# A change to a kernel

A Trainium2 kernel in raw Bass. Each change is traced through the code before it is run; then its result is given, and at the end why.

## The inputs

From the reference program:

~~~python
D_MODEL = 1024
BATCH = 1
SEQ = 1024
DEPTH = 2
GLA_HEADS = 4
GLA_DV = D_MODEL // 8
GLA_DK = GLA_DV // 2
GLA_LOWRANK = 16
GLA_TAU = 16.0
GLA_CHUNK = 64
DIFF_HEADS = 4
DIFF_DV = D_MODEL // 8
DIFF_DQK = DIFF_DV // 2
Q_BLOCK = 128
REL_BUCKETS = 32
REL_MAX_DIST = 128
MIX_WIDTH = GLA_HEADS * GLA_DV + DIFF_HEADS * DIFF_DV
D_FF = -(-8 * D_MODEL // (3 * 256)) * 256
RMS_EPS = 1e-6
IN_SIZES = [
    GLA_HEADS * GLA_DK,
    GLA_HEADS * GLA_DK,
    GLA_HEADS * GLA_DV,
    GLA_HEADS * GLA_DV,
    GLA_LOWRANK,
    DIFF_HEADS * 2 * DIFF_DQK,
    DIFF_HEADS * 2 * DIFF_DQK,
    DIFF_HEADS * DIFF_DV,
]
IN_WIDTH = sum(IN_SIZES)
IN_SPLITS = [int(s) for s in np.cumsum(IN_SIZES)[:-1]]
kernel_name = "hymba_gla_diffattn_t5bias_sandwich_adaln"
_drawn_inputs = setup_inputs
def setup_inputs(seed: int = 0) -> dict:
    key = jax.random.key(seed)
    ks = jax.random.split(key, 16)
    f32 = jnp.float32
    nrm = lambda k, shape, s: jax.random.normal(k, shape, f32) * s
    return {
        "x": nrm(ks[0], (BATCH, SEQ, D_MODEL), 1.0),
        "c": nrm(ks[1], (BATCH, D_MODEL), 1.0),
        "w_mod": nrm(ks[2], (DEPTH, D_MODEL, 6 * D_MODEL), 0.5 * D_MODEL ** -0.5),
        "b_mod": nrm(ks[3], (DEPTH, 6 * D_MODEL), 0.02),
        "norm_gains": 1.0 + nrm(ks[4], (DEPTH, 4, D_MODEL), 0.05),
        "w_in": nrm(ks[5], (DEPTH, D_MODEL, IN_WIDTH), D_MODEL ** -0.5),
        "w_gla_gate": nrm(ks[6], (DEPTH, GLA_LOWRANK, GLA_HEADS * GLA_DK), GLA_LOWRANK ** -0.5),
        "b_gla_gate": nrm(ks[7], (DEPTH, GLA_HEADS * GLA_DK), 0.1),
        "gla_norm": 1.0 + nrm(ks[8], (DEPTH, GLA_DV), 0.05),
        "diff_lambda": nrm(ks[9], (DEPTH, 4, DIFF_DQK), 0.1),
        "diff_norm": 1.0 + nrm(ks[10], (DEPTH, DIFF_DV), 0.05),
        "rel_bias": nrm(ks[11], (REL_BUCKETS, DIFF_HEADS), 0.5),
        "w_out": nrm(ks[12], (DEPTH, MIX_WIDTH, D_MODEL), MIX_WIDTH ** -0.5),
        "w_gate_up": nrm(ks[13], (DEPTH, D_MODEL, 2 * D_FF), D_MODEL ** -0.5),
        "w_down": nrm(ks[14], (DEPTH, D_FF, D_MODEL), D_FF ** -0.5),
    }
def setup_inputs(seed=0):
    import zlib
    import numpy as np
    out = dict(_drawn_inputs(seed))
    spreads = {}
    factors = {'b_gla_gate': 3.736, 'gla_norm': 4.142, 'diff_lambda': 4.811, 'diff_norm': 3.144}
    for name, (base, spread) in spreads.items():
        noise = np.random.default_rng([zlib.crc32(name.encode()), seed]).standard_normal(out[name].shape)
        drawn = base * np.exp(spread * noise) if base else spread * noise
        out[name] = __import__('jax').numpy.asarray(drawn.astype(out[name].dtype))
    for name, factor in factors.items():
        out[name] = (out[name] * factor).astype(out[name].dtype)
    return out
~~~

## The kernel

This version passes the check below. Parts that the changes do not touch are left out, as marked.

~~~python
import math
import numpy as np
import concourse.bass as bass
from concourse import mybir
from contextlib import ExitStack
F32 = mybir.dt.float32
F32R = mybir.dt.float32r
ACT = mybir.ActivationFunctionType
ALU = mybir.AluOpType
AX = mybir.AxisListType
D = 1024
S = 1024
L = 2
P = 128
KT = D // P
NT = S // P
HALF = 512
LOW = 16
DK = 64
DV = 128
CH = 64
HEADS = 4
# ... lines 23 to 32 left out
N_COL = N_GV + 4
N_OUT = N_COL + 16
N_FF = N_OUT + KT
N_DOWN = N_FF + 2 * JT
GROUPS = ((0, 1, 2), (3, 4, 5), (6, 7))
# ... lines 38 to 44 left out
RAW_USES = [sum(raw_of(s) == r for s in range(DSTEPS)) for r in range(3)]
P_A, P_B, P_G = 0, 8, 16
P_GN, P_DN, P_LAM, P_BG, NPAR = 48, 49, 50, 51, 53
R_BM, R_GAIN, R_REST, NKEPT = 0, MODS, MODS + 4 * KT, MODS + 4 * KT + 5
MOD1 = 2 * KT
MOD2 = MODS - MOD1
MRING = 4
ACCS = MODS // KT
# ... lines 53 to 62 stand in the diff
        sum(p) for p in STEPS[h][:b]) + (STEPS[h][b][0] if part else 0)
def halves_ended(h, b):
    a = steps_before(h, b, 0)
    return range(a // 8, (a + sum(STEPS[h][b])) // 8)
Y_PAIR = ((0, 1, 2, 3, 0, 1, 0, 1), (0, 1, 2, 3, 0, 1, 2, 3))
T_PAIR = ((2, 2, 2, 0, 1, 0, 2, 3), (2, 2, 3, 2, 3, 2, 3, 2))
T_AFTER = ((2, 2, 2, 4, 5, 4, 6, 7), (2, 2, 3, 2, 3, 2, 3, 2))
VK = 4
C_ID, C_MASK, C_LAM = 0, P, 2 * P
# ... lines 72 to 84 left out
    for at in range(3 * P - 1):
# ... lines 86 to 95 left out
def build(nc, x, c, w_mod, b_mod, gains, w_in, w_gate, b_gate, gla_norm, lam_w, diff_norm,
          rel_bias, w_out, w_gu, w_down, consts, onehot, skew, gates, out):
    ctx = ExitStack()
    with ctx:
        floor = -(-nc.sbuf_base // 32) * 32
        where = {"top": floor}
        def sb(name, shape, dt=F32, over=None, skip=0):
            if over is None:
                at = where[name] = where["top"]
                where["top"] += -(-math.prod(shape[1:]) // 8) * 32
            else:
                at = where[over] + 4 * skip
            return nc.alloc_sbuf_tensor_at(name, shape, dt, offset=at)
        def sem(name):
            return ctx.enter_context(nc.semaphore(name))
        hT = sb("hT", [P, 2, KT, S], F32R)
        wsp = sb("wsp", [P, 2, 2, SLOT], F32R)
        raw = sb("raw", [P, 2, SLOT])
        F = sb("F", [P, JT * S])
# ... lines 115 to 118 left out
        cur = sb("cur", [P, NPAR])
        gaT = sb("gaT", [LOW, 2, S], F32R)
        asp = sb("asp", [P, 2 * S], F32R, over="gaT")
        vtmp = sb("vtmp", [P, S], over="gaT")
# ... lines 123 to 130 left out
        ps = ctx.enter_context(nc.psum_tensor("ps", [P, 8, 512], F32))
        ident = cst[:, C_ID:C_ID + P]
        gmask = cst[:, C_MASK:C_MASK + P]
        Fq, Fgv, Fsr, Fgq, Fgk, Flg = 0, 8192, 12288, 16384, 18432, 20480
        Fk, Fv = (4096, 6144), (5120, 7168)
        Fp, Fat = 16384, 20480
# ... lines 137 to 161 left out
        def aslot(g, k, z):
            w = P * len(GROUPS[g])
            at = (2 * (k % 2) + z) * 3 * P if g < 2 else (2 * (k % 4) + z) * 2 * P
# ... lines 165 to 220 left out
        s_gv, s_gr = sem("s_gv"), sem("s_gr")
        s_fh, s_fe = sem("s_fh"), sem("s_fe")
        s_vt, s_ve, s_sr = sem("s_vt"), sem("s_ve"), sem("s_sr")
        s_gz = sem("s_gz")
        s_gs0 = sem("s_gs0")
        s_gsc, s_gD, s_gE, s_gC = sem("s_gsc"), sem("s_gD"), sem("s_gE"), sem("s_gC")
# ... lines 227 to 233 stand in the diff
        s_ex, s_rc, s_co, s_ad = sem("s_ex"), sem("s_rc"), sem("s_co"), sem("s_ad")
        s_at, s_ate, s_pv = sem("s_at"), sem("s_ate"), sem("s_pv")
        s_asq, s_ams, s_ars, s_on = sem("s_asq"), sem("s_ams"), sem("s_ars"), sem("s_on")
# ... lines 237 to 256 left out
        def own_share(m):
            if m < 3 or m > 14:
                return range(0)
            at = 0 if m == 3 else 2 + 3 * (m - 4) if m < 12 else 26 + 2 * (m - 12)
# ... lines 261 to 263 left out
        def evacuated(l, f, hf=1):
            return l * 24 + (f + 1 if f < NT else NT + 2 * (f - NT) + hf + 1)
# ... lines 266 to 275 left out
        def wait_y(eng, l, c, t):
            if c == 0 and t == 2:
                eng.wait_ge(s_pe, l * SLOTS + N_OUT + KT + CREDIT)
            elif c == 0:
                eng.wait_ge(s_y, l * 12 + (t + 1 if t < 2 else t))
            elif t in (2, 5, 7):
                eng.wait_ge(s_pe, l * SLOTS + N_DOWN + JT * (t // 3 + 1) + CREDIT)
            else:
                eng.wait_ge(s_y, l * 12 + 7 + t - t // 3 + 1)
# ... lines 285 to 291 stand in the diff
        @block.sync
        def _(sp):
            sp.dma_start(cst[:], consts).then_inc(s_cst, 16)
            at = 0
            for src in (gains.rearrange("l i (k p) -> (l i k) p", p=P), gla_norm, diff_norm,
                        b_gate.rearrange("l (k p) -> (l k) p", p=P),
                        c.rearrange("b (k p) -> (b k) p", p=P)):
                n = src.shape[0]
                sp.dma_start(rows_in[at:at + n, 0:P], src).then_inc(s_small, 16)
                at += n
# ... lines 302 to 320 left out
            for l in range(0, L):
                def load(g, r, dst, src):
                    sp.wait_ge(s_lo, g + 1)
                    apart(sp)
                    sp.dma_start(dst, src).then_inc(s_raw[r], 16)
# ... lines 326 to 386 left out
        def _(pool):
            def load_x(src, pairs):
                for i in pairs:
                    apart(pool)
                    pool.dma_start(F[:, 2048 * i:2048 * i + 2048].rearrange("p (t d) -> p t d", t=2),
                                   src[:, 2 * i:2 * i + 2, :]).then_inc(s_xl[i], 16)
# ... lines 393 to 409 left out
            def fetch(l, c, t):
# ... lines 411 to 414 left out
                src = xi if l == 0 and c == 0 else xv
                pool.dma_start(xt[t % 3], src[:, t, :]).then_inc(s_xr[t % 3], 16)
# ... lines 417 to 419 left out
            for l in range(0, L):
# ... lines 421 to 425 left out
                src = bass.AP(tensor=skew.tensor, offset=skew.offset + P - 1,
# ... lines 427 to 493 left out
        def _(act):
            def hi(l, n, np_=P, w=SLOT):
# ... lines 496 to 498 left out
                nc.scalar.activation(wsp[0:np_, r, 0, 0:w], raw[0:np_, r, 0:w],
                                     ACT.Copy).then_inc(s_hi, 1)
            def hi_ff(l, i, q):
# ... lines 502 to 505 left out
                nc.scalar.activation(wsp[:, r, 0, :], raw[:, r, :], ACT.Copy).then_inc(s_hi, 1)
            def pair(r):
                return ps[:, 2 * r:2 * r + 2, :].rearrange("p a b -> p (a b)")
# ... lines 509 to 512 left out
            for l in range(0, L):
# ... lines 514 to 538 left out
                def norm_hi(c, t):
# ... lines 540 to 543 left out
                    if c:
                        to = to.rearrange("p (a b) n -> p a b n", b=2)
                        src = as_k(vt[c][t % 2], c)
                    else:
                        src = kn(vt[c][t % 2])
                    nc.scalar.activation(to, src, ACT.Copy).then_inc(s_hh, 1)
# ... lines 550 to 563 left out
                def hT_hi(c0, t):
# ... lines 565 to 579 left out
                    nc.scalar.activation(hT[:, 0, :, t * P:t * P + P],
                                         F[:, Fv4 + D * (t % 4):Fv4 + D * (t % 4) + D]
                                         .rearrange("p (k n) -> p k n", k=KT),
                                         ACT.Copy).then_inc(s_hh, 1)
# ... lines 584 to 587 left out
                nc.scalar.activation(gaT[:, 0, :], pair(0)[0:LOW], ACT.Copy).then_inc(s_gah, 1)
                for n, dst in ((N_GK0, Fgk), (N_WG, None), (N_GK1, Fgk + S), (N_GQ0, Fgq),
# ... lines 590 to 592 left out
                    if dst is not None:
                        b = {N_GK0: 1, N_GK1: 0, N_GQ0: 1, N_GQ1: 0}[n]
                        nc.scalar.activation(F[:, dst:dst + S], pair(b), ACT.Copy).then_inc(s_tev, 1)
# ... lines 596 to 618 left out
                def column_to(f, a, b):
# ... lines 620 to 622 left out
                    o = {"gr": Fsr + S * h, "q": Fq + S * h, "k": Fk[h % 2]}[kind]
                    return F[:, o + a:o + b]
                def column_scale(f):
                    return DK ** -0.5 if COLUMNS[f][0] == "q" else 1.0
                def column_out(f):
# ... lines 628 to 630 left out
                    nc.scalar.activation(column_to(f, 0, S), pair(f % 2), ACT.Copy,
                                         scale=column_scale(f)).then_inc(s_fe, 1)
                def half_out(f, hf):
# ... lines 634 to 642 stand in the diff
                    act.wait_ge(s_fe, evacuated(l, h))
                    o = F[:, Fsr + S * h:Fsr + S * h + S]
                    nc.scalar.activation(o, o, ACT.Silu).then_inc(s_gr, 1)
                def gla_square(t):
                    act.wait_ge(s_gO, l * NT + t + 1)
                    nc.scalar.activation(Wsq, ps[:, 7, :], ACT.Square).then_inc(s_gsq, 1)
# ... lines 649 to 658 left out
                gate_silu(2)
                gate_silu(3)
# ... lines 661 to 676 stand in the diff
                    seen = groups_before(b - 1) if b >= 1 else groups_before(NT - 1) - groups_before(NT)
                    act.wait_ge(s_at, 1 + g0 + (seen if b or h else 0))
                    act.wait_ge(s_mx, u0 + u + 1)
                    at = Fp + 2048 * (b % 2) + 1024 * m
                    nc.scalar.activation(F[:, at:at + n], pair(1 + m)[:, 0:n], ACT.Exp,
                                         bias=ast[:, A_NM + u:A_NM + u + 1],
                                         accum_out=ast[:, A_R + u:A_R + u + 1]
                                         ).then_inc(s_ex, 1)
                def hi_out(k):
# ... lines 686 to 692 stand in the diff
                        act.wait_ge(s_ol, 1 + l * 8 + HEADS)
# ... lines 694 to 738 stand in the diff
                    act.wait_ge(s_asq, 1 + b0 + b)
                    nc.scalar.activation(Wj, ps[:, 7, 0:DV], ACT.Square,
                                         accum_out=Wf[0][:, h * NT + b:h * NT + b + 1]
                                         ).then_inc(s_asq, 1)
                    nc.scalar.activation(F[:, Fq + h * S + b * DV:Fq + h * S + b * DV + DV],
                                         ps[:, 7, 0:DV], ACT.Copy).then_inc(s_on, 1)
                exps(0, 0, 0)
                exps(0, 0, 1)
# ... lines 747 to 760 stand in the diff
                y_square(0, 2, s_xss, y0(0) + 1)
                x_square(0, 1, s_yss, y0(2) + 1)
# ... lines 763 to 793 left out
                def hi_down(s):
# ... lines 795 to 797 left out
                    nc.scalar.activation(wdown(s, 0), raw_down(s, 4, 2), ACT.Copy).then_inc(s_hi, 1)
                def hi_act(s):
# ... lines 800 to 805 left out
                    nc.scalar.activation(aslot(g, k, 0), acts[:, k, c0:c0 + P * len(GROUPS[g])],
                                         ACT.Copy).then_inc(s_ah, 1)
                for i in range(0, JT // 2):
                    for jj in range(2):
# ... lines 810 to 818 left out
                        nc.scalar.activation(W[:, 1024 + 1024 * jj:2048 + 1024 * jj],
                                             pair(2 * jj), ACT.Silu).then_inc(s_f1, 1)
# ... lines 821 to 869 left out
        def _(dve):
            v = nc.vector
            def pair(r):
                return ps[:, 2 * r:2 * r + 2, :].rearrange("p a b -> p (a b)")
# ... lines 874 to 894 left out
            v.tensor_copy(cols[:, P:P + L * MODS], ps[:, 1, P:P + L * MODS]).then_inc(s_cols, 1)
# ... lines 896 to 940 left out
            for l in range(0, L):
# ... lines 942 to 1011 left out
                def gla_gates(t):
                    at = l * NT + t
# ... lines 1014 to 1020 left out
                    dve.wait_ge(s_gsc, at + 1)
                    dve.wait_ge(s_gE, 1 + at)
# ... lines 1023 to 1029 left out
                    dve.wait_ge(s_gE, 1 + at + 1)
# ... lines 1031 to 1038 left out
                    v.tensor_tensor(a2(Wkd), k, a2(We[2]), ALU.mult).then_inc(s_gC, 1)
# ... lines 1040 to 1046 left out
                def gla_tile(t):
                    at = l * NT + t
                    dve.wait_ge(s_gA, at + 1)
                    v.tensor_copy(Wkn, ps[:, 4, 0:256])
                    v.tensor_tensor(Wam.rearrange("p (h n) -> p h n", h=HEADS),
                                    ps[:, 5, :].rearrange("p (h n) -> p h n", h=HEADS),
                                    gmask.unsqueeze(1).to_broadcast([P, HEADS, P]),
                                    ALU.mult).then_inc(s_gd, 1)
                    dve.wait_ge(s_gU, at + 1)
                    for e in range(2):
                        for p in range(2):
                            src, dst = Ws[2 * (t % 2) + e], Ws[(2 * (t % 2) + e + 1) % 4]
# ... lines 1059 to 1062 left out
                        last.then_inc(s_gS, 1)
                        dve.wait_ge(s_gS, at * 2 + (e + 1))
                    if t + 1 < NT:
                        gla_gates(t + 1)
                    dve.wait_ge(s_gsq, at + 1)
                    v.tensor_reduce(st[:, S_GSS:S_GSS + 4], Wsq.rearrange("p (h n) -> p h n", h=4),
                                    AX.X, ALU.add).then_inc(s_gss, 1)
                    dve.wait_ge(s_gss, at + 1)
                    v.tensor_scalar(st[:, S_GMS:S_GMS + 4], st[:, S_GSS:S_GSS + 4], 1.0 / DV, EPS,
                                    ALU.mult, ALU.add).then_inc(s_gms, 1)
                    lo_sums(N_COL + t + 2)
                    dve.wait_ge(s_grs, at + 1)
                    o = F[:, Fgv + 512 * t:Fgv + 512 * t + 512]
                    v.tensor_tensor(o.rearrange("p (h n) -> p h n", h=HEADS),
                                    ps[:, 7, :].rearrange("p (h n) -> p h n", h=HEADS),
                                    st[:, S_GRS:S_GRS + HEADS].unsqueeze(2)
                                    .to_broadcast([P, HEADS, DV]), ALU.mult).then_inc(s_gG, 1)
# ... lines 1080 to 1082 left out
                for t in range(NT):
# ... lines 1084 to 1087 left out
                    v.tensor_copy(F[:, Fgv + 512 * t:Fgv + 512 * t + 512], ps[:, t, :]
                                  ).then_inc(s_gv, 1)
                lo_sums(N_GV + 5)
                for t in range(NT):
# ... lines 1092 to 1116 stand in the diff
                    at, n = l * 64 + h * 16 + 2 * b + m, (b + 1) * P
                    w = min(n, NEAR)
                    dve.wait_ge(s_qk, 1 + at + 1)
                    near = pair(1 + m)[:, n - w:n]
                    o = h * NEAR + NEAR - w
                    v.tensor_tensor(near, near, bias[:, o:o + w], ALU.add).then_inc(s_ba, 1)
                    dve.wait_ge(s_ba, at + 1)
                    v.tensor_reduce(ast[:, A_NM + 2 * b + m:A_NM + 2 * b + m + 1],
                                    pair(1 + m)[:, 0:n], AX.X, ALU.max, negate=True
                                    ).then_inc(s_mx, 1)
                def combine(h, b):
# ... lines 1128 to 1134 left out
                    v.tensor_scalar(ast[:, A_CO + b:A_CO + b + 1], ast[:, A_R + i:A_R + i + 1],
                                    ast[:, A_RI + i + 1:A_RI + i + 2], cur[:, P_LAM:P_LAM + 1],
                                    ALU.mult, ALU.mult).then_inc(s_co, 1)
# ... lines 1138 to 1140 left out
                    v.scalar_tensor_tensor(p0, p1, ast[:, A_CO + b:A_CO + b + 1], p0,
                                           ALU.mult, ALU.add).then_inc(s_ad, 1)
                def head_mean(h):
                    a = slice(NT * h, NT * h + NT)
                    at = (l * HEADS + h) * 4
                    dve.wait_ge(s_on, 1 + l * 32 + 8 * h + 8)
                    dve.wait_ge(s_ad, l * 32 + 8 * h + 8)
                    v.reciprocal(Wf[2][:, a], Wf[1][:, a]).then_inc(s_fin, 1)
                    dve.wait_ge(s_fin, at + 1)
                    v.tensor_tensor(Wf[3][:, a], Wf[0][:, a], Wf[2][:, a], ALU.mult).then_inc(s_fin, 1)
                    dve.wait_ge(s_fin, at + 2)
                    v.tensor_tensor(Wf[3][:, a], Wf[3][:, a], Wf[2][:, a], ALU.mult).then_inc(s_fin, 1)
                    dve.wait_ge(s_fin, at + 3)
                    v.tensor_scalar(Wf[4][:, a], Wf[3][:, a], 1.0 / DV, EPS, ALU.mult, ALU.add
                                    ).then_inc(s_ams, 1)
                def head_scale(h):
                    a = slice(NT * h, NT * h + NT)
                    dve.wait_ge(s_ars, l * HEADS + h + 1)
                    v.tensor_tensor(Wf[3][:, a], Wf[5][:, a], Wf[2][:, a], ALU.mult).then_inc(s_fin, 1)
                    dve.wait_ge(s_fin, (l * HEADS + h) * 4 + 4)
                    o = F[:, Fq + S * h:Fq + S * h + S].rearrange("p (b n) -> p b n", b=NT)
                    v.tensor_tensor(o, o, Wf[3][:, a].unsqueeze(2).to_broadcast([P, NT, DV]),
                                    ALU.mult).then_inc(s_ov, 1)
                def lo_out(k):
                    n = N_OUT + k
                    dve.wait_ge(s_hi, l * SLOTS + n + 1)
                    v.tensor_tensor(wres(k, 1), raw[:, n % 2, :], wres(k, 0).bitcast(F32),
                                    ALU.subtract).then_inc(s_lo, 1)
                def head(h):
                    for b in range(NT):
                        combine(h, b)
                        if h == 0 and b == 7:
                            gated(2)
                        for m in range(2):
                            if b < NT - 1:
                                maxes(h, b + 1, m)
# ... lines 1177 to 1186 stand in the diff
                        for i in halves_ended(h, b):
                            f = NT + i // 2
# ... lines 1189 to 1214 stand in the diff
                    j = yj(l, c, t)
                    dve.wait_ge(s_yss, j + 1)
                    v.tensor_scalar(st[:, S_MS + 8 + t:S_MS + 9 + t], st[:, S_SS + 8 + t:S_SS + 9 + t],
                                    1.0 / D, EPS, ALU.mult, ALU.add).then_inc(s_yms, 1)
                def y_mul(c, t):
# ... lines 1220 to 1223 left out
                    v.scalar_tensor_tensor(tmp[c][t % 2], as8(c, t, pair(Y_PAIR[c][t])),
                                           st[:, S_RS + 8 + t:S_RS + 9 + t], as8(c, t, gb),
                                           ALU.mult, ALU.mult).then_inc(s_yu, 1)
# ... lines 1227 to 1232 left out
                def x_mean(c, t):
                    j = yj(l, c, t)
                    dve.wait_ge(s_xss, j + 1)
                    v.tensor_scalar(st[:, S_MS + 16 + t:S_MS + 17 + t],
                                    st[:, S_SS + 16 + t:S_SS + 17 + t],
                                    1.0 / D, EPS, ALU.mult, ALU.add).then_inc(s_xms, 1)
                def x_scale(c, t):
# ... lines 1240 to 1242 left out
                    src = xt[t % 3].rearrange("p (a n) -> p a n", a=4) if c else xt[t % 3]
                    v.tensor_scalar(xn[c][t % 2], src, st[:, S_RS + 16 + t:S_RS + 17 + t], None,
                                    ALU.mult).then_inc(s_xn, 1)
                def norm_v(c, t):
# ... lines 1247 to 1251 left out
                    src = pair(T_PAIR[1 - c][t])
# ... lines 1253 to 1257 left out
                def norm_lo(c, t):
                    dve.wait_ge(s_hh, nj(l, c, t) + 1)
                    to, top = hT[:, 1, :, t * P:t * P + P], hT[:, 0, :, t * P:t * P + P].bitcast(F32)
                    if c:
                        to = to.rearrange("p (a b) n -> p a b n", b=2)
                        top = top.rearrange("p (a b) n -> p a b n", b=2)
                        src = as_k(vt[c][t % 2], c)
                    else:
                        src = kn(vt[c][t % 2])
                    v.tensor_tensor(to, src, top, ALU.subtract).then_inc(s_hl, 1)
# ... lines 1268 to 1273 left out
                y_mean(0, 2)
                y_sum(0, 1)
                y_mul(0, 2)
# ... lines 1277 to 1283 stand in the diff
                norm_v(0, 0)
                x_scale(0, 2)
                y_mean(0, 3)
# ... lines 1287 to 1337 left out
                for j in range(JT):
# ... lines 1339 to 1353 left out
                    v.tensor_tensor(F[:, j * 1024:j * 1024 + 1024],
                                    W[:, 1024 + 1024 * (j % 2):2048 + 1024 * (j % 2)],
                                    pair(2 * (j % 2) + 1), ALU.mult).then_inc(s_f2, 1)
# ... lines 1357 to 1423 left out
        def _(pe):
            mm = nc.tensor.matmul
            def pair(r):
                return ps[:, 2 * r:2 * r + 2, :].rearrange("p a b -> p (a b)")
# ... lines 1428 to 1434 left out
            nc.tensor.transpose(ps[:, 1, P:P + L * MODS], rows_in[0:L * MODS, P:2 * P],
                                ident[0:L * MODS, 0:L * MODS]).then_inc(s_rows, 1)
# ... lines 1437 to 1451 left out
            for l in range(0, L):
                def split(n):
                    pe.wait_ge(s_lo, l * SLOTS + n + 1 + CREDIT)
# ... lines 1455 to 1505 left out
                for i in range(4):
                    p, hf = i // 2, i % 2
# ... lines 1508 to 1541 left out
                def fill(a, b):
                    for s in range(a, b):
                        f, hf, k = s // 16, s // 8 % 2, s % 8
                        late, n = f >= NT, N_COL + f
                        bank = hf if late else 2 * (f % 2) + hf
                        if s % 16 == 0:
                            split(n)
                        if k == 0:
                            if f < 2:
                                pe.wait_ge(s_gv, l * NT + 2 * f + 2)
                            elif f < NT:
                                pe.wait_ge(s_fe, evacuated(l, f - 2))
# ... lines 1554 to 1560 stand in the diff
                                     lambda z: wsp[:, n % 2, z, k * P:k * P + P],
                                     lambda z: hT[:, z, k, HALF * hf:HALF * hf + HALF],
                                     k == 0, k == KT - 1)
                        if s % 16 == 7 and late:
# ... lines 1565 to 1580 stand in the diff
                    fill(16 * t, 16 * t + 6)
                    if t == 0:
                        pe.wait_ge(s_gv, l * NT + NT)
                    pe.wait_ge(s_gC, at + 1)
                    for p in range(2):
                        nc.tensor.transpose(ps[:, 4, p * P:p * P + P], Wkd[:, p * P:p * P + P],
                                            ident)
                    for h in range(HEADS):
                        p, b = h // 2, DK * (h % 2)
                        last = mm(ps[:, 5, h * P:h * P + P], Wke[:, p * P:p * P + P],
# ... lines 1591 to 1599 left out
                    pe.wait_ge(s_gd, at + 1)
# ... lines 1601 to 1609 left out
                    pe.wait_ge(s_gG, 1 + at)
                    for h in range(HEADS):
                        o = Fgv + 512 * t + h * DV
                        mm(ps[:, 7, h * DV:(h + 1) * DV], Wam[:, h * P:h * P + P],
                           F[:, o:o + DV], start=(h == 0), stop=False, skip_group_check=True)
                    pe.wait_ge(s_gS, at * 2 + 1)
                    for h in range(HEADS):
                        p = h // 2
                        o = ps[:, 7, h * DV:(h + 1) * DV]
# ... lines 1619 to 1621 left out
                                      Ws[2 * (t % 2) + e][:, p * P:p * P + P],
                                      start=False, stop=(e == 1), skip_group_check=True)
# ... lines 1624 to 1639 stand in the diff
                    if b == 0:
                        pe.wait_ge(s_fe, evacuated(l, (7, 8, 11, 14)[h]))
                    for c0 in range(0, n, 512):
                        w = min(512, n - c0)
                        for m in range(2):
                            rows = slice(DK * m, DK * m + DK)
                            last = mm(pair(1 + m)[:, c0:c0 + w],
                                      F[rows, Fq + h * S + b * P:Fq + h * S + b * P + P],
                                      F[rows, Fk[h % 2] + c0:Fk[h % 2] + c0 + w],
                                      start=True, stop=True)
                            if c0 + w == n:
                                last.then_inc(s_qk, 1)
# ... lines 1652 to 1716 stand in the diff
                        for z, zz in ((0, 0), (0, 1), (1, 0)):
                            for h in range(2):
                                last = mm(pair(p)[:, 512 * h:512 * h + 512], stat(z, k), wgt(zz, k, h),
# ... lines 1720 to 1722 left out
                def out_tile(t, ks):
                    if ks[0] == 0 and t >= 3:
                        if t == 3:
                            pe.wait_ge(s_ol, 1 + l * 8 + 8)
                        else:
# ... lines 1728 to 1747 stand in the diff
                out_tile(4, low)
                turn(0, 1)
                out_tile(4, high).then_inc(s_y, 1)
                turn(0, 2)
                out_tile(5, low)
                turn(0, 3)
                out_tile(5, high).then_inc(s_y, 1)
                turn(0, 4)
                out_tile(6, range(KT)).then_inc(s_y, 1)
                out_tile(7, low)
                turn(0, 5)
                out_tile(7, high).then_inc(s_y, 1)
# ... lines 1760 to 1838 left out
~~~

## The check

Each version is built for the chip and then run in the instruction-level simulator with its race detector on. The run must end, and the outputs must be finite and agree with the reference within bounds. A version can fail by a data race, a semaphore race, a deadlock, NaN or inf, wrong values, a read of memory that it has not written, or a refusal by the build. The simulator fills memory that was never written with NaN and refuses most reads of bytes that still belong to an earlier tile.

## Change 1, to the kernel above

~~~diff
--- before.py
+++ after.py
@@ -53,10 +53,10 @@
 COLUMNS = (("gr", 0), ("gr", 1), ("gr", 2), ("gr", 3), ("q", 0), ("k", 0), ("v", 0), ("q", 1),
            ("k", 1), ("v", 1), ("q", 2), ("k", 2), ("v", 2), ("q", 3), ("k", 3), ("v", 3))
 EARLY = 4
-STEPS = (((3, 3), (3, 3), (0, 0), (0, 0), (3, 3), (3, 3), (4, 0), (0, 0)),
-         ((0, 3), (3, 3), (4, 3), (3, 3), (4, 3), (3, 3), (4, 3), (3, 3)),
-         ((0, 3), (3, 3), (4, 3), (3, 3), (4, 3), (3, 3), (4, 3), (3, 3)),
-         ((0, 0),) * 8)
+STEPS = (((3, 3), (3, 3), (0, 0), (0, 2), (3, 3), (3, 3), (2, 0), (0, 0)),
+         ((0, 2), (3, 2), (3, 3), (3, 3), (3, 2), (3, 3), (3, 2), (3, 2)),
+         ((0, 3), (3, 2), (3, 4), (3, 3), (4, 3), (3, 4), (3, 2), (4, 4)),
+         ((0, 4), (4, 0), (0, 0), (0, 0), (0, 0), (0, 0), (0, 0), (0, 0)))
 O_AT = (2, 3, 0, 4, 5, 1)
 def steps_before(h, b, part):
     return EARLY + sum(sum(p) for hh in range(h) for p in STEPS[hh]) + sum(
@@ -227,7 +227,7 @@
         s_gA, s_gd, s_gU, s_gS = sem("s_gA"), sem("s_gd"), sem("s_gU"), sem("s_gS")
         s_gO, s_gsq, s_gss, s_gms = sem("s_gO"), sem("s_gsq"), sem("s_gss"), sem("s_gms")
         s_grs, s_gG = sem("s_grs"), sem("s_gG")
-        s_oT, s_ov = sem("s_oT"), sem("s_ov")
+        s_of, s_oT, s_ov = sem("s_of"), sem("s_oT"), sem("s_ov")
         s_oh, s_ol = sem("s_oh"), sem("s_ol")
         s_fin = sem("s_fin")
         s_qk, s_ba, s_mx = sem("s_qk"), sem("s_ba"), sem("s_mx")
@@ -285,7 +285,11 @@
         def down_step(l, s):
             return l * SLOTS + N_DOWN + s
         def groups_before(b):
-            return b + max(0, b - 4)
+            return b + max(0, b - 4) + b // NT
+        def group_tiles(b, g):
+            return range((0, 4, 7)[g], min((4, 7, 8)[g], b + 1))
+        def turned_in(g, w):
+            return ps[:, 7, DV:DV + w] if g == 1 else ps[:, 6, 0:w]
         xv = out.rearrange("(t p) d -> p t d", p=P)
         def apart(eng):
             eng.nop(nofuse=True)
@@ -634,9 +638,11 @@
                     if hf == 0:
                         act.wait_ge(s_fh, l * NT + f - NT + 1)
                         if COLUMNS[f][0] == "v":
-                            act.wait_ge(s_vt, l * HEADS * 2 + 2 * COLUMNS[f][1])
+                            act.wait_ge(s_vt, (l * HEADS + COLUMNS[f][1] - 1) * 2 + 1)
                     else:
                         act.wait_ge(s_pe, l * SLOTS + N_COL + f + 1 + CREDIT)
+                        if COLUMNS[f][0] == "v":
+                            act.wait_ge(s_vt, (l * HEADS + COLUMNS[f][1] - 1) * 2 + 2)
                     nc.scalar.activation(column_to(f, HALF * hf, HALF * hf + HALF), ps[:, hf, :],
                                          ACT.Copy, scale=column_scale(f)).then_inc(s_fe, 1)
                 def gate_silu(h):
@@ -661,16 +667,15 @@
                 def oT_hi(h):
                     act.wait_ge(s_pe, l * SLOTS + N_OUT + CREDIT)
                     if h < HEADS:
-                        act.wait_ge(s_sr, l * HEADS + h + 1)
+                        act.wait_ge(s_sr, l * 8 + 2 * h + 2)
                         nc.scalar.activation(hT[:, 0, h, :], F[:, Fsr + S * h:Fsr + S * h + S],
                                              ACT.Copy).then_inc(s_oh, 1)
                     else:
-                        act.wait_ge(s_oT, l * 8 + h + 1)
-                        src = pair(0) if h < 2 * HEADS - 1 else pair(3)
-                        nc.scalar.activation(hT[:, 0, h, :], src, ACT.Copy,
+                        act.wait_ge(s_oT, l * HEADS + h - HEADS + 1)
+                        nc.scalar.activation(hT[:, 0, h, :], pair(3), ACT.Copy,
                                              scale=cur[:, P_DN:P_DN + 1]).then_inc(s_oh, 1)
                 def counts(h):
-                    return l * 64 + h * 16, l * 32 + h * 8, l * 48 + h * 12
+                    return l * 64 + h * 16, l * 32 + h * 8, l * 52 + h * 13
                 def exps(h, b, m):
                     u0, b0, g0 = counts(h)
                     n, u = (b + 1) * P, 2 * b + m
@@ -686,7 +691,7 @@
                     n = N_OUT + k
                     act.wait_ge(s_raw[n % 2], raw_in(l, n))
                     if k < 2:
-                        act.wait_ge(s_oT, l * 8 + HEADS)
+                        act.wait_ge(s_of, l * 8 + 8)
                     elif k == 2:
                         act.wait_ge(s_pv, 1 + l * 32 + 24)
                     elif k < 5:
@@ -694,45 +699,42 @@
                     elif k < 6:
                         act.wait_ge(s_pv, 1 + l * 32 + 32)
                     else:
-                        act.wait_ge(s_at, 1 + l * 48 + 48)
+                        act.wait_ge(s_at, 1 + l * 52 + 52)
                     nc.scalar.activation(wres(k, 0), raw[:, n % 2, :], ACT.Copy).then_inc(s_hi, 1)
                 def head(h):
                     u0, b0, g0 = counts(h)
                     def probs(b, g):
                         j = groups_before(b) + g
-                        w = min(512, (b + 1) * P - 512 * g)
+                        w = P * len(group_tiles(b, g))
                         act.wait_ge(s_at, 1 + g0 + j + 1)
                         act.wait_ge(s_pv, 1 + b0 + b)
-                        nc.scalar.activation(F[:, Fat + 512 * g:Fat + 512 * g + w], ps[:, 6, 0:w],
-                                             ACT.Copy).then_inc(s_ate, 1)
+                        o = Fat + P * group_tiles(b, g)[0]
+                        nc.scalar.activation(F[:, o:o + w], turned_in(g, w), ACT.Copy
+                                             ).then_inc(s_ate, 1)
                     for b in range(NT):
-                        if b < NT - 1:
-                            exps(h, b + 1, 0)
-                        elif h < HEADS - 1:
-                            exps(h + 1, 0, 0)
-                        if b < NT - 1:
-                            exps(h, b + 1, 1)
-                        elif h < HEADS - 1:
-                            exps(h + 1, 0, 1)
                         if b:
                             outs(h, b - 1)
                         elif h:
                             outs(h - 1, NT - 1)
-                        probs(b, 0)
-                        if b >= 4:
-                            probs(b, 1)
+                        for m in range(2):
+                            if b < NT - 1:
+                                exps(h, b + 1, m)
+                            elif h < HEADS - 1:
+                                exps(h + 1, 0, m)
+                        for g in range(groups_before(b + 1) - groups_before(b)):
+                            probs(b, g)
                         for i in halves_ended(h, b):
                             f, hf = NT + i // 2, i % 2
                             half_out(f, hf)
                             if hf and f < 14:
                                 hi(l, N_COL + f + 2)
                         if h == HEADS - 1:
-                            if 1 <= b <= 4:
-                                oT_hi(b - 1)
-                            if b in (4, 5, 6):
-                                oT_hi(b)
-                            if b in (5, 6):
-                                hi_out(b - 5)
+                            if b < 2:
+                                hi_out(b)
+                            elif b < 6:
+                                oT_hi(b - 2)
+                            else:
+                                hi_out(b - 4)
                 def outs(h, b):
                     u0, b0, g0 = counts(h)
                     act.wait_ge(s_pv, 1 + b0 + b + 1)
@@ -747,14 +749,12 @@
                 for h in range(0, HEADS):
                     head(h)
                 outs(HEADS - 1, NT - 1)
-                for k in range(2, 5):
-                    hi_out(k)
-                oT_hi(2 * HEADS - 1)
-                for k in range(5, KT):
-                    hi_out(k)
+                for h in range(HEADS):
+                    oT_hi(HEADS + h)
+                    hi_out(4 + h)
                 def y0(t):
                     return yj(l, 0, t)
-                act.wait_ge(s_ate, 1 + l * 48 + 48)
+                act.wait_ge(s_ate, 1 + l * 52 + 52)
                 y_square(0, 0, s_xss, yj(l, 0, 0))
                 y_square(0, 1, s_yss, y0(0) + 1)
                 x_square(0, 0, s_yss, y0(1) + 1)
@@ -1092,25 +1092,24 @@
                     gla_tile(t)
                     if l == 0 and t == 4:
                         own_mod_columns()
-                def values_out(h):
+                def values_out(h, g):
+                    dve.wait_ge(s_vt, (l * HEADS + h) * 2 + g + 1)
+                    o = Fv[h % 2] + HALF * g
+                    v.tensor_copy(F[:, o:o + HALF], ps[:, g, :]).then_inc(s_ve, 1)
+                def gated(h):
+                    dve.wait_ge(s_gr, l * HEADS + h + 1)
                     for g in range(2):
-                        dve.wait_ge(s_vt, (l * HEADS + h) * 2 + g + 1)
-                        o = Fv[h % 2] + HALF * g
-                        v.tensor_copy(F[:, o:o + HALF], ps[:, g, :]).then_inc(s_ve, 1)
-                def gated(h):
-                    dve.wait_ge(s_oT, l * 8 + h + 1)
-                    dve.wait_ge(s_gr, l * HEADS + h + 1)
-                    o = F[:, Fsr + S * h:Fsr + S * h + S]
-                    v.scalar_tensor_tensor(o, pair(0), cur[:, P_GN:P_GN + 1], o,
-                                           ALU.mult, ALU.mult).then_inc(s_sr, 1)
+                        dve.wait_ge(s_of, l * 8 + 2 * h + g + 1)
+                        o = F[:, Fsr + S * h + HALF * g:Fsr + S * h + HALF * g + HALF]
+                        v.scalar_tensor_tensor(o, ps[:, g, :], cur[:, P_GN:P_GN + 1], o,
+                                               ALU.mult, ALU.mult).then_inc(s_sr, 1)
                 def oT_lo(h):
                     dve.wait_ge(s_oh, l * 8 + h + 1)
                     if h < HEADS:
                         v.tensor_tensor(hT[:, 1, h, :], F[:, Fsr + S * h:Fsr + S * h + S],
                                         hT[:, 0, h, :].bitcast(F32), ALU.subtract).then_inc(s_ol, 1)
                     else:
-                        src = pair(0) if h < 2 * HEADS - 1 else pair(3)
-                        v.scalar_tensor_tensor(hT[:, 1, h, :], src, cur[:, P_DN:P_DN + 1],
+                        v.scalar_tensor_tensor(hT[:, 1, h, :], pair(3), cur[:, P_DN:P_DN + 1],
                                                hT[:, 0, h, :].bitcast(F32), ALU.mult,
                                                ALU.subtract).then_inc(s_ol, 1)
                 def maxes(h, b, m):
@@ -1177,10 +1176,12 @@
                             elif h < HEADS - 1:
                                 maxes(h + 1, 0, m)
                         if b == 0 and h:
-                            values_out(h)
+                            values_out(h, 0)
+                        if h == 1 and b == 0 or h > 1 and b == 2:
+                            values_out(h, 1)
                         if b == 1 and h:
                             head_mean(h - 1)
-                        if b == 2 and h:
+                        if b == 3 and h:
                             head_scale(h - 1)
                         if h == 0 and b in (2, 3, 7):
                             gated({2: 0, 3: 1, 7: 3}[b])
@@ -1189,26 +1190,26 @@
                             if i % 2 and f < 14:
                                 lo(l, N_COL + f + 2)
                         if h == HEADS - 1:
-                            if 1 <= b <= 4:
-                                oT_lo(b - 1)
-                            if b in (4, 5, 6):
-                                oT_lo(b)
-                            if b in (5, 6):
-                                lo_out(b - 5)
+                            if b < 2:
+                                lo_out(b)
+                            elif b < 6:
+                                oT_lo(b - 2)
+                            else:
+                                lo_out(b - 4)
                 dve.wait_ge(s_bias, l * 16 + 16)
                 maxes(0, 0, 0)
                 maxes(0, 0, 1)
-                values_out(0)
+                values_out(0, 0)
+                values_out(0, 1)
                 for h in range(0, HEADS):
                     head(h)
                 head_mean(HEADS - 1)
-                for k in range(2, 4):
-                    lo_out(k)
+                oT_lo(HEADS)
+                lo_out(4)
                 head_scale(HEADS - 1)
-                lo_out(4)
-                oT_lo(2 * HEADS - 1)
-                for k in range(5, KT):
-                    lo_out(k)
+                for h in range(1, HEADS):
+                    oT_lo(HEADS + h)
+                    lo_out(4 + h)
                 def as8(c, t, a):
                     return a.rearrange("p (a n) -> p a n", a=8) if c and t % 2 else a
                 def y_mean(c, t):
@@ -1277,7 +1278,7 @@
                 x_mean(0, 0)
                 x_mean(0, 1)
                 y_sum(0, 2)
-                dve.wait_ge(s_oT, l * 8 + 8)
+                dve.wait_ge(s_oT, l * HEADS + HEADS)
                 x_scale(0, 0)
                 x_scale(0, 1)
                 x_mean(0, 2)
@@ -1554,7 +1555,7 @@
                             elif f in (8, 10, 13):
                                 pe.wait_ge(s_ve, (l * HEADS + {8: 0, 10: 1, 13: 2}[f]) * 2 + hf + 1)
                             elif f == 9:
-                                pe.wait_ge(s_sr, l * HEADS + 2)
+                                pe.wait_ge(s_sr, l * 8 + 2 + hf + 1)
                             else:
                                 pe.wait_ge(s_fe, evacuated(l, f - 1, hf))
                         last = three(ps[:, bank, :],
@@ -1565,16 +1566,15 @@
                             last.then_inc(s_fh, 1)
                         if s % 16 == 15:
                             last.then_inc(s_pe, 1)
-                def turn_values(h):
+                def turn_values(h, g):
                     f = {0: 6, 1: 9, 2: 12, 3: 15}[h]
                     if h == 1:
-                        pe.wait_ge(s_sr, l * HEADS + HEADS)
-                    for g in range(2):
-                        pe.wait_ge(s_fe, evacuated(l, f, g))
-                        for t in range(4 * g, 4 * g + 4):
-                            last = nc.tensor.transpose(ps[:, g, t % 4 * P:t % 4 * P + P],
-                                                       vtmp[:, t * P:t * P + P], ident)
-                        last.then_inc(s_vt, 1)
+                        pe.wait_ge(s_sr, l * 8 + 6 + g + 1)
+                    pe.wait_ge(s_fe, evacuated(l, f, g))
+                    for t in range(4 * g, 4 * g + 4):
+                        last = nc.tensor.transpose(ps[:, g, t % 4 * P:t % 4 * P + P],
+                                                   vtmp[:, t * P:t * P + P], ident)
+                    last.then_inc(s_vt, 1)
                 apart(pe)
                 for t in range(NT):
                     at = l * NT + t
@@ -1624,16 +1624,16 @@
                     last.then_inc(s_gO, 1)
                 def to_features(h):
                     pe.wait_ge(s_gG, 1 + l * NT + NT)
-                    if h == 0:
-                        pe.wait_ge(s_fe, evacuated(l, 8))
-                    elif h == 2:
-                        pe.wait_ge(s_fe, evacuated(l, 9))
-                    else:
-                        pe.wait_ge(s_sr, l * HEADS + h)
-                    for t in range(NT):
-                        o = Fgv + 512 * t + DV * h
-                        last = nc.tensor.transpose(pair(0)[:, t * P:t * P + P], F[:, o:o + DV], ident)
-                    last.then_inc(s_oT, 1)
+                    for g in range(2):
+                        if h % 2:
+                            pe.wait_ge(s_sr, l * 8 + 2 * (h - 1) + g + 1)
+                        else:
+                            pe.wait_ge(s_fe, evacuated(l, 8 + h // 2, g))
+                        for t in range(4 * g, 4 * g + 4):
+                            o = Fgv + 512 * t + DV * h
+                            last = nc.tensor.transpose(ps[:, g, t % 4 * P:t % 4 * P + P],
+                                                       F[:, o:o + DV], ident)
+                        last.then_inc(s_of, 1)
                 def scores(h, b):
                     n = (b + 1) * P
                     pe.wait_ge(s_ex, 1 + l * 64 + h * 16 + 2 * b)
@@ -1652,65 +1652,35 @@
                 def turned(h, b, g):
                     if g == 0:
                         pe.wait_ge(s_ad, l * 32 + h * 8 + b + 1)
-                    pe.wait_ge(s_ate, 1 + l * 48 + h * 12 + groups_before(b) + g)
-                    for t in range(4 * g, min(4 * g + 4, b + 1)):
+                    elif g == 1:
+                        pe.wait_ge(s_on, 1 + l * 32 + h * 8 + b)
+                    else:
+                        pe.wait_ge(s_ate, 1 + l * 52 + h * 13 + groups_before(b) + 1)
+                    tiles = group_tiles(b, g)
+                    for t in tiles:
                         o = Fp + 2048 * (b % 2) + P * t
-                        last = nc.tensor.transpose(ps[:, 6, t % 4 * P:t % 4 * P + P],
+                        at = P * (t - tiles[0])
+                        last = nc.tensor.transpose(turned_in(g, P * len(tiles))[:, at:at + P],
                                                    F[:, o:o + P], ident)
                     last.then_inc(s_at, 1)
                 def weighted(h, b):
                     b0 = l * 32 + h * 8
                     pe.wait_ge(s_on, 1 + b0 + b)
-                    pe.wait_ge(s_ate, 1 + l * 48 + h * 12 + groups_before(b + 1))
-                    if b == 0:
-                        pe.wait_ge(s_ve, (l * HEADS + h) * 2 + 2)
+                    pe.wait_ge(s_ate, 1 + l * 52 + h * 13 + groups_before(b + 1))
+                    if b in (0, 4):
+                        pe.wait_ge(s_ve, (l * HEADS + h) * 2 + 1 + b // 4)
                     for t in range(b + 1):
                         last = mm(ps[:, 7, 0:DV], F[:, Fat + P * t:Fat + P * t + P],
                                   values(h, t), start=(t == 0), stop=(t == b))
                     last.then_inc(s_pv, 1)
                 def to_features_d(h):
                     pe.wait_ge(s_ov, l * HEADS + h + 1)
-                    if h == 0:
-                        pe.wait_ge(s_ve, (l * HEADS + 3) * 2 + 2)
-                    else:
+                    if h:
                         pe.wait_ge(s_ol, 1 + l * 8 + HEADS + h)
                     for t in range(NT):
                         o = Fq + S * h + DV * t
-                        last = nc.tensor.transpose(pair(0 if h < 3 else 3)[:, t * P:t * P + P],
-                                                   F[:, o:o + DV], ident)
+                        last = nc.tensor.transpose(pair(3)[:, t * P:t * P + P], F[:, o:o + DV], ident)
                     last.then_inc(s_oT, 1)
-                def head(h):
-                    for b in range(NT):
-                        if b < NT - 1:
-                            scores(h, b + 1)
-                        elif h < HEADS - 1:
-                            scores(h + 1, 0)
-                        a = NT * 16 + steps_before(h, b, 0)
-                        if b == 0 and h:
-                            turn_values(h)
-                        if h == 0 and b in (2, 3, 7):
-                            to_features({2: 0, 3: 1, 7: 3}[b])
-                        if h == HEADS - 1 and b in (4, 5, 6):
-                            to_features_d(b - 4)
-                        fill(a, a + STEPS[h][b][0])
-                        if b:
-                            weighted(h, b - 1)
-                        elif h:
-                            weighted(h - 1, NT - 1)
-                        turned(h, b, 0)
-                        fill(a + STEPS[h][b][0], a + sum(STEPS[h][b]))
-                        if b >= 4:
-                            turned(h, b, 1)
-                        if h == 0 and b == 6:
-                            to_features(2)
-                turn_values(0)
-                pe.wait_ge(s_gd, l * NT + NT)
-                pe.wait_ge(s_gS, l * NT * 2 + NT * 2)
-                scores(0, 0)
-                fill(NT * 16, NT * 16 + EARLY)
-                for h in range(0, HEADS):
-                    head(h)
-                weighted(HEADS - 1, NT - 1)
                 def y_mms(c, t, stat, wgt, ks, k_end):
                     p = Y_PAIR[c][t]
                     for k in ks:
@@ -1728,20 +1698,61 @@
                             pe.wait_ge(s_yu, 1 + yj(l, 0, {4: 0, 5: 1, 6: 4, 7: 5}[t]) + 1)
                     return y_mms(0, t, lambda z, k: hT[:, z, k, t * P:t * P + P],
                                  lambda zz, k, h: wres(k, zz)[:, 512 * h:512 * h + 512], ks, KT - 1)
+                def out_first(k):
+                    split(N_OUT + k)
+                    pe.wait_ge(s_ol, 1 + l * 8 + k + 1)
+                    pe.wait_ge(s_ve, (l * HEADS + 3) * 2 + 2)
+                    out_tile(0, (k,))
+                def head(h):
+                    for b in range(NT):
+                        if b < NT - 1:
+                            scores(h, b + 1)
+                        elif h < HEADS - 1:
+                            scores(h + 1, 0)
+                        a = NT * 16 + steps_before(h, b, 0)
+                        if b == 0 and h:
+                            turn_values(h, 0)
+                        if h == 1 and b == 0:
+                            turn_values(h, 1)
+                        if h == 0 and b in (2, 3):
+                            to_features(b - 2)
+                        if b:
+                            weighted(h, b - 1)
+                        elif h:
+                            weighted(h - 1, NT - 1)
+                        fill(a, a + STEPS[h][b][0])
+                        turned(h, b, 0)
+                        if b >= 4:
+                            turned(h, b, 1)
+                        if h > 1 and b == 2:
+                            turn_values(h, 1)
+                        if h == 0 and b in (6, 7):
+                            to_features(b - 4)
+                        if h == HEADS - 1 and b in (5, 6):
+                            out_first(b - 5)
+                        fill(a + STEPS[h][b][0], a + sum(STEPS[h][b]))
+                        if b == NT - 1:
+                            turned(h, b, 2)
+                turn_values(0, 0)
+                turn_values(0, 1)
+                pe.wait_ge(s_gd, l * NT + NT)
+                pe.wait_ge(s_gS, l * NT * 2 + NT * 2)
+                scores(0, 0)
+                fill(NT * 16, NT * 16 + EARLY)
+                for h in range(0, HEADS):
+                    head(h)
+                weighted(HEADS - 1, NT - 1)
                 pe.wait_ge(s_ex, 1 + l * 64 + 64)
                 for k in range(KT):
                     split(N_OUT + k)
-                    if k == 0:
-                        pe.wait_ge(s_ol, 1 + l * 8 + 7)
-                    elif k == KT - 1:
-                        pe.wait_ge(s_ol, 1 + l * 8 + 8)
-                    for t in GROUPS[0]:
+                    pe.wait_ge(s_ol, 1 + l * 8 + k + 1)
+                    for t in GROUPS[0][1 if k < 2 else 0:]:
                         last = out_tile(t, (k,))
                         if k == KT - 1 and t < 2:
                             last.then_inc(s_y, 1)
                     last.then_inc(s_pe, 1)
-                    if k == 2:
-                        to_features_d(HEADS - 1)
+                    if k < HEADS:
+                        to_features_d(k)
                 low, high = range(0, 4), range(4, KT)
                 out_tile(3, range(KT)).then_inc(s_y, 1)
                 turn(0, 0)
~~~

### Trace

1. Hunks in order, no judgement.
- `STEPS`: redistributes the late fill steps over heads and blocks; head 3 now gets 8.
- New semaphore `s_of`.
- `groups_before` gains `b // NT`; new `group_tiles` (tiles 0-3, 4-6, 7) and `turned_in` (bank 7 columns 128 up for group 1, bank 6 otherwise).
- `half_out`: `vtmp` waits per half on `s_vt`.
- `oT_hi`: `s_sr` counted 8 a layer, `s_oT` 4 a layer, source always `pair(3)` for the attention heads. `counts`: 52/13 groups.
- `hi_out`, ACT `head`: `outs` moved ahead of `exps`; the head-3 placements of `oT_hi` and `hi_out` change.
- ACT tail: `oT_hi(4..7)` alternates with `hi_out(4..7)`.
- DVE `values_out(h, g)`, `gated` by half, `oT_lo` from `pair(3)`, matching reorder of head and tail; `s_oT` wait 4 a layer.
- PE: f == 9 wait, `turn_values(h, g)`, `to_features` by half, `turned`, `weighted`, `to_features_d` into `pair(3)` with fewer waits, `out_first`, `head`, final k loop.

2. Does `STEPS` still cover 128 late steps? Head 0: 6+6+0+2+6+6+2+0 = 28. Head 1: 2+5+6+6+5+6+5+5 = 40. Head 2: 3+5+7+6+7+7+5+8 = 48. Head 3: 4+4 = 8. With `EARLY` 4 the total is 128. Starts: h1 b0 = 32, h2 b0 = 72, h3 b0 = 120, end 128 at h3 b1.

3. Group counts. `groups_before(8)` = 8+4+1 = 13 and `groups_before(7)` = 10, so b = 7 has 3 groups and b = 4..6 have 2. Four heads give 52. For `exps(h, 0)`, `seen` = 10 - 13 = -3, meaning everything through block 6 of the previous head is turned, which is the same parity of `Fp`. For b = 7, `seen` = `groups_before(6)` = 8, all groups through block 5. Both hold.

4. Bank 6 and 7 within a head. Group 0 waits `s_ate` for all earlier groups, and group 2 waits `groups_before(7) + 1`, the evacuation of group 0; bank 6 is safe. Group 1 has at most 3 tiles, columns 128..512 of bank 7. Does it collide with `outs(h, b - 1)`, which reads `ps[:, 7, 0:DV]`? `pe.wait_ge(s_on, 1 + l * 32 + h * 8 + b)` is met only after that Copy, so ACT has left the bank. `weighted(h, b)` then waits `groups_before(b + 1)` evacuations before it writes bank 7. Closed.

5. Could the moved `outs` deadlock? ACT at b waits for `weighted(h, b-1)`; PE issues `scores(h, b+1)`, then `weighted(h, b-1)`, then `turned(h, b, ·)`. `weighted(h, b-1)` needs probs of b-1, evacuated in the previous ACT trip. `turned(h, 7, 2)` needs `probs(7, 0)`, behind `exps(h+1, 0)`, whose scores lead PE trip 7. No cycle.

6. Banks 0 and 1, PE order. f 8 ends at step 16 (h0 b1); `to_features(0)` at b2 waits `evacuated(l, 8, g)`. `to_features(1)` at b3 waits `s_sr` 1 and 2 (`gated(0)`). f 9 waits `s_sr` 3 and 4 (`gated(1)`). f 9 ends at 32 in b6; `to_features(2)` waits `evacuated(l, 9, g)`, then `to_features(3)` waits `s_sr` 5 and 6 from `gated(2)`, which DVE runs before its `maxes` of b7. `turn_values(1, g)` waits `s_sr` 7 and 8. Counts agree.

7. Middle and last heads. f 10 starts at 32, after `turn_values(1)`, waiting `s_ve` 3 and 4. f 12 hf 0 ends at 72, and `turn_values(2, 0)` at h2 b0 waits its evacuation; hf 1 ends at 80 (h2 b1), and `turn_values(2, 1)` is at b2. f 13 hf 0 at 80 waits `values_out(2, 0)` and hf 1 at 88 waits `values_out(2, 1)`, issued by DVE at b2. f 15 ends at 128 in h3 b1, and `turn_values(3, 1)` at h3 b2 follows. `weighted` waits the second half of the values at b = 4. `scores(3, 0)` at h2 b7 needs f 14 hf 1, which ended at 112 in h2 b6. Closed.

8. `vtmp`: hf 0 of v(h) waits `turn_values(h-1, 0)`, hf 1 waits `(h-1, 1)`; each half is tiles 0-3 or 4-7, matching g. Closed.

9. `out_first(0)` at h3 b5 and `out_first(1)` at b6 write `pair(0)`. They wait `lo_out(k)` (DVE b0, b1), `oT_lo(k)` (b2, b3) and `s_ve` for both halves of head 3. Nothing else in head 3 touches banks 0 and 1 after that, so tile 0's partial sum survives to the k loop, which skips tile 0 for k < 2 by `GROUPS[0][1 if k < 2 else 0:]`. Tile 0 takes each k once.

10. The k loop and `to_features_d` into `pair(3)`, banks 6 and 7. Who still uses those banks at k = 0? PE issues `weighted(HEADS - 1, NT - 1)` into `ps[:, 7, 0:DV]`. ACT's `outs(3, 7)` waits for its `s_pv`, then reads bank 7 twice: Square into `Wj`, and Copy with `.then_inc(s_on, 1)`.

11. PE's waits between that `weighted` and the first transpose into bank 7: `s_ex` at 64 (`exps(3, 7)`, issued in ACT trip b6); `split(N_OUT)`, whose `s_lo` is `lo_out(0)` of h3 b0; `s_ol` for `oT_lo(0)` of b2; then `s_ov` at `l * HEADS + 1`, `head_scale(0)`, which DVE did at h1 b3. With h = 0, `if h:` skips the `s_ol` wait. `out_tile` for t = 1, 2 takes no `t >= 3` branch. Does `weighted(3, 7)` itself help? It waits `s_on` 1+l*32+24+7, which is `outs(3, 6)`, and all 52 evacuations, `probs(7, 2)`. ACT issues `hi_out(3)` and then `outs(3, 7)` after those.

12. So no wait reaches `outs(3, 7)`. `to_features_d(0)` transposes t = 4 into `pair(3)[:, 512:640]`, which is `ps[:, 7, 0:128]`, the exact columns ACT is reading. Twelve or so matmuls to tiles 1 and 2 stand between, but that is time and not order. The Trainium skill's PSUM page says a TensorE write and a ScalarE read of one bank and quadrant must be held apart by a semaphore.

13. Was it covered before? Only `to_features_d(3)` went to `pair(3)`, and its `s_ov` of 4 comes from `head_scale(3)`, behind `head_mean(3)`, which waits `s_on` for all 8 outputs of head 3. Heads 0-2 used `pair(0)`. The change moves head 0 to `pair(3)` without that chain.

14. Remaining tail: `to_features_d(1..3)` wait `oT_lo(4..6)`, which read `pair(3)` after `oT_hi`, so they are ordered, and `oT_lo(4)` follows `head_mean(3)`. k = 4 needs `oT_lo(4)` and `lo_out(4)`, both available. `hi_out` regions: k = 0, 1 wait `s_of` 8, k = 2 the values of head 2, k = 3 `oT_lo(3)`; no conflict. No deadlock appears.

15. Weighing: the counts, fill order and banks 0-6 hold. The one open access is `to_features_d(0)` writing bank 7 with nothing ordering it after `outs(3, 7)`. It is present in layer 0 on every run as a missing order, whether or not the timing overlaps. The lines left out could matter by a wait that leads back to `outs(3, 7)`, and nothing printed suggests that. The forecast is a data race on PSUM bank 7.

Verdict before the run: it fails with a data race (chance of passing: 7 in 100).

### Result

The version failed with a data race.

~~~text
PsumBankConflict: PSUM bank conflict (core 0): Activation READ(ps) and the earlier PE WRITE(ps) both use PSUM bank 7, partitions 0-31, and nothing orders them: the earlier instruction is PE instruction #2129 and engine Activation is only synchronized with PE instructions through #2110.
Prior Instruction I-10661 :  PE Matmult out=[dt.float32@ps_set+3840:[[4096, 128], [1, 128]]] in=[dt.float32@cst_54_set:[[260, 128], [1, 128]], dt.float32@F_52_set+768:[[22528, 128], [1, 128]]] start_tensor_calc=True stop_tensor_calc=True is_transpose=True tile_size=(128, 128) tile_position=(0, 0) 
Current Instruction I-2258 : ACT Activation wait:S[s_asq]>=32 out=[dt.float32@W_53_set+3072:[[5120, 128], [1, 128]], dt.float32@W_53_set+3231:[[5120, 128], [1, 1]]] in=[dt.float32@ps_set+3584:[[4096, 128], [1, 128]], 0, 1, 0] func=ActivationFunctionType.Square  update:S[s_asq]++1
~~~

## Trying a fix

Step 12 found it. ACT I-2258, at `s_asq` 32, is `outs(3, 7)`'s Square in layer 0; PE I-10661, reading F+768 and writing ps+3840, is tile 6 of `to_features_d(0)` in bank 7. A repair can make that call wait for `s_on` through head 3's last Copy.

~~~diff
--- before.py
+++ after.py
@@ -1678,4 +1678,6 @@
                     if h:
                         pe.wait_ge(s_ol, 1 + l * 8 + HEADS + h)
+                    else:
+                        pe.wait_ge(s_on, 1 + l * 32 + 32)
                     for t in range(NT):
                         o = Fq + S * h + DV * t
~~~

The count 1 + l * 32 + 32 includes the Copy of `outs(3, 7)`, which follows the Square on ACT, so both reads end before PE writes `pair(3)`. That output needs `weighted(3, 7)`, issued earlier, and no transpose, so no cycle appears. Heads 1 to 3 stay ordered by `oT_lo`. The next `s_on` increment belongs to the next layer, after this wait. The remaining risk is a second fault in the rebuilt tail, behind left-out lines. Chance of passing: 86 in 100.

The patched version passed the check.

The run confirms that the added `s_on` wait closes the conflict and that the rebuilt tail ends with right values; the patched version was not run on a chip. The patch cures the fault. It gives up the overlap of `outs(3, 7)` with the head 0 transposes of t = 0 to 3, which write bank 6 alone. Placing the wait before t = 4 would keep that overlap. The other hunks were not tested alone.

## Why change 1 failed

The deciding rule is the Trainium skill's PSUM page: two engines may not use one bank and quadrant at once, disjoint columns included. A chip could collide too, when the accesses overlap. Of the `to_features_d` calls in the passing kernel only head 3's used `pair(3)`, behind `head_scale(3)` and so `head_mean(3)`, which waits for `s_on`.

The trace in hindsight. Steps 11 and 12 decided it, and they hold.

Step 4 is false where it says "Group 0 waits `s_ate` for all earlier groups": `turned` with g = 0 now waits on `s_ad` alone. For b of 1 or more the `s_ate` order comes from the preceding `weighted(h, b - 1)`, whose count is `groups_before(b)`; at b = 0 of a later head it comes from `weighted(h - 1, NT - 1)`. The conclusion of the step stands.

Step 14's "no conflict" for `hi_out` rests partly on left-out lines, among them the layout of `wres`. The pass of the patched version supports the remaining counts and the absence of a deadlock in the simulator only.

To carry over. When a change sends a transpose to another PSUM bank, find the last ScalarE or VectorE access, read or write, to that bank in the same quadrants, and check that the transpose's waits reach it and that the next such access waits for the transpose; a wait that served the old bank may be met long before.
